# A change to a kernel

A Trainium2 kernel in Tile for eight cores. Each change is traced through the code before it is run; then its result is given, and at the end why.

## The reference

~~~python
import jax, jax.numpy as jnp
from jax import lax
import numpy as np
D_MODEL = 1024
BATCH = 1
SEQ = 1024
DEPTH = 1
CHUNK = 64
N_MEM = 256
HGRN_HEADS = 4
HGRN_DK = 128
HGRN_DV = 128
HGRN_QK = HGRN_HEADS * HGRN_DK
HGRN_WIDTH = HGRN_HEADS * HGRN_DV
SB_HEADS = 8
SB_HEAD_DIM = 64
SB_WIDTH = SB_HEADS * SB_HEAD_DIM
SB_BLOCK = 128
XATTN_HEADS = 4
XATTN_HEAD_DIM = D_MODEL // XATTN_HEADS
D_FF = ((8 * D_MODEL // 3 + 255) // 256) * 256
EPS = 1e-6
IN_SIZES = (HGRN_QK, HGRN_QK, HGRN_WIDTH, HGRN_WIDTH, SB_WIDTH, SB_WIDTH, SB_WIDTH)
IN_OFFSETS = tuple(int(v) for v in np.cumsum(IN_SIZES)[:-1])
D_IN = int(sum(IN_SIZES))
kernel_name = 'hybrid_hgrn2_stickbreaking_xattn_block'
def rms_norm(x, gain):
    xf = x.astype(jnp.float32)
    y = xf * lax.rsqrt(jnp.mean(xf * xf, axis=-1, keepdims=True) + EPS)
    return (y * gain.astype(jnp.float32)).astype(x.dtype)
def hgrn2_mixer(q, f_pre, i, g, lb, norm_gain):
    B, T, _ = q.shape
    nc = T // CHUNK
    f32 = jnp.float32
    lbf = lb.astype(f32)
    q = jax.nn.silu(q.astype(f32))
    f = lbf + (1.0 - lbf) * jax.nn.sigmoid(f_pre.astype(f32))
    k = 1.0 - f
    log_f = jnp.log(f)
    def to_chunks(t, d):
        return t.reshape(B, nc, CHUNK, HGRN_HEADS, d).transpose(1, 0, 3, 2, 4)
    qc = to_chunks(q, HGRN_DK)
    kc = to_chunks(k, HGRN_DK)
    lfc = to_chunks(log_f, HGRN_DK)
    vc = to_chunks(i.astype(f32), HGRN_DV)
    tri = jnp.tril(jnp.ones((CHUNK, CHUNK), dtype=bool))[:, :, None]
    def step(S, xs):
        q_c, k_c, lf_c, v_c = xs
        b = jnp.cumsum(lf_c, axis=-2)
        diff = b[:, :, :, None, :] - b[:, :, None, :, :]
        decay = jnp.where(tri, jnp.exp(jnp.where(tri, diff, 0.0)), 0.0)
        scores = jnp.einsum('bhtd,bhsd,bhtsd->bhts', q_c, k_c, decay)
        o = (jnp.einsum('bhts,bhsv->bhtv', scores, v_c)
             + jnp.einsum('bhtd,bhdv->bhtv', q_c * jnp.exp(b), S))
        b_last = b[:, :, -1:, :]
        S = (jnp.exp(b_last[:, :, 0, :])[..., None] * S
             + jnp.einsum('bhsd,bhsv->bhdv', k_c * jnp.exp(b_last - b), v_c))
        return S, o
    S0 = jnp.zeros((B, HGRN_HEADS, HGRN_DK, HGRN_DV), f32)
    _, o = lax.scan(step, S0, (qc, kc, lfc, vc))
    o = o.transpose(1, 0, 3, 2, 4).reshape(B, T, HGRN_HEADS, HGRN_DV)
    o = rms_norm(o, norm_gain.reshape(HGRN_HEADS, HGRN_DV)).reshape(B, T, HGRN_WIDTH)
    return (o * jax.nn.silu(g.astype(f32))).astype(g.dtype)
def stick_breaking_mixer(q, k, v):
    B, T, _ = q.shape
    f32 = jnp.float32
    nq = T // SB_BLOCK
    scale = SB_HEAD_DIM ** -0.5
    qh = q.astype(f32).reshape(B, T, SB_HEADS, SB_HEAD_DIM).transpose(0, 2, 1, 3)
    kh = k.astype(f32).reshape(B, T, SB_HEADS, SB_HEAD_DIM).transpose(0, 2, 1, 3)
    vh = v.astype(f32).reshape(B, T, SB_HEADS, SB_HEAD_DIM).transpose(0, 2, 1, 3)
    qb = qh.reshape(B, SB_HEADS, nq, SB_BLOCK, SB_HEAD_DIM).transpose(2, 0, 1, 3, 4)
    key_pos = jnp.arange(T)
    def block(args):
        q_blk, blk = args
        z = jnp.einsum('bhqd,bhkd->bhqk', q_blk, kh) * scale
        q_pos = blk * SB_BLOCK + jnp.arange(SB_BLOCK)
        causal = key_pos[None, :] < q_pos[:, None]
        log_rest = jnp.where(causal, jax.nn.log_sigmoid(-z), 0.0)
        between = lax.cumsum(log_rest, axis=3, reverse=True) - log_rest
        log_a = jax.nn.log_sigmoid(z) + between
        a = jnp.where(causal, jnp.exp(log_a), 0.0)
        return jnp.einsum('bhqk,bhkd->bhqd', a, vh)
    o = lax.map(block, (qb, jnp.arange(nq)))
    o = o.transpose(1, 0, 3, 2, 4).reshape(B, T, SB_WIDTH)
    return o.astype(q.dtype)
def cross_attention(h, m, w_q, w_kv, w_o):
    B, T, _ = h.shape
    f32 = jnp.float32
    q = (h @ w_q).reshape(B, T, XATTN_HEADS, XATTN_HEAD_DIM)
    k, v = jnp.split(m @ w_kv, 2, axis=-1)
    k = k.reshape(B, N_MEM, XATTN_HEADS, XATTN_HEAD_DIM)
    v = v.reshape(B, N_MEM, XATTN_HEADS, XATTN_HEAD_DIM)
    s = jnp.einsum('bthd,bnhd->bhtn', q.astype(f32), k.astype(f32)) * (XATTN_HEAD_DIM ** -0.5)
    p = jax.nn.softmax(s, axis=-1)
    o = jnp.einsum('bhtn,bnhd->bthd', p, v.astype(f32)).reshape(B, T, D_MODEL)
    return o.astype(h.dtype) @ w_o
def swiglu(h, w_in, w_out):
    gate, up = jnp.split(h @ w_in, 2, axis=-1)
    return (jax.nn.silu(gate) * up) @ w_out
def setup_float32(seed: int = 0) -> dict:
    key = jax.random.key(0)
    ks = jax.random.split(key, 20)
    def w(k, shape, fan_in):
        return jax.random.normal(k, shape, jnp.float32) * fan_in ** -0.5
    def gain(k, shape):
        return 1.0 + 0.02 * jax.random.normal(k, shape, jnp.float32)
    return dict(
        x=jax.random.normal(ks[0], (BATCH, SEQ, D_MODEL), jnp.float32),
        mem=jax.random.normal(ks[1], (BATCH, N_MEM, D_MODEL), jnp.float32),
        g_mix=gain(ks[2], (DEPTH, D_MODEL)),
        w_in=w(ks[3], (DEPTH, D_MODEL, D_IN), D_MODEL),
        lb_table=0.5 * jax.random.normal(ks[4], (DEPTH + 1, HGRN_QK), jnp.float32),
        g_hgrn=gain(ks[5], (DEPTH, HGRN_WIDTH)),
        w_gate=w(ks[6], (DEPTH, D_MODEL, 2 * D_MODEL), D_MODEL),
        w_proj_a=w(ks[7], (DEPTH, HGRN_WIDTH, D_MODEL), HGRN_WIDTH),
        w_proj_b=w(ks[8], (DEPTH, SB_WIDTH, D_MODEL), SB_WIDTH),
        w_out=w(ks[9], (DEPTH, D_MODEL, D_MODEL), D_MODEL),
        g_xattn=gain(ks[10], (DEPTH, D_MODEL)),
        g_mem=gain(ks[11], (DEPTH, D_MODEL)),
        w_xq=w(ks[12], (DEPTH, D_MODEL, D_MODEL), D_MODEL),
        w_xkv=w(ks[13], (DEPTH, D_MODEL, 2 * D_MODEL), D_MODEL),
        w_xo=w(ks[14], (DEPTH, D_MODEL, D_MODEL), D_MODEL),
        g_ffn=gain(ks[15], (DEPTH, D_MODEL)),
        w_ffn_in=w(ks[16], (DEPTH, D_MODEL, 2 * D_FF), D_MODEL),
        w_ffn_out=w(ks[17], (DEPTH, D_FF, D_MODEL), D_FF),
        g_final=gain(ks[18], (D_MODEL,)),
    )
def reference_float32(x, mem, g_mix, w_in, lb_table, g_hgrn, w_gate, w_proj_a, w_proj_b, w_out,
              g_xattn, g_mem, w_xq, w_xkv, w_xo, g_ffn, w_ffn_in, w_ffn_out, g_final):
    lb_all = jnp.cumsum(jax.nn.softmax(lb_table.astype(jnp.float32), axis=0), axis=0)
    for l in range(DEPTH):
        h = rms_norm(x, g_mix[l])
        q_a, f_a, i_a, o_a, q_b, k_b, v_b = jnp.split(h @ w_in[l], IN_OFFSETS, axis=-1)
        y_a = hgrn2_mixer(q_a, f_a, i_a, o_a, lb_all[l], g_hgrn[l])
        y_b = stick_breaking_mixer(q_b, k_b, v_b)
        gate_a, gate_b = jnp.split(jax.nn.sigmoid(h @ w_gate[l]), 2, axis=-1)
        merged = gate_a * (y_a @ w_proj_a[l]) + gate_b * (y_b @ w_proj_b[l])
        x = x + merged @ w_out[l]
        x = x + cross_attention(rms_norm(x, g_xattn[l]), rms_norm(mem, g_mem[l]),
                                w_xq[l], w_xkv[l], w_xo[l])
        x = x + swiglu(rms_norm(x, g_ffn[l]), w_ffn_in[l], w_ffn_out[l])
    return rms_norm(x, g_final)
_drawn_inputs = setup_float32
def setup_float32(seed=0):
    import zlib
    import numpy as np
    out = dict(_drawn_inputs(seed))
    spreads = {}
    factors = {'g_mix': 4.231,
     'lb_table': 2.915,
     'g_hgrn': 8.0,
     'g_xattn': 8.0,
     'g_mem': 8.0,
     'g_ffn': 14.431,
     'g_final': 8.453}
    for name, (base, spread) in spreads.items():
        noise = np.random.default_rng([zlib.crc32(name.encode()), seed]).standard_normal(out[name].shape)
        drawn = base * np.exp(spread * noise) if base else spread * noise
        out[name] = __import__('jax').numpy.asarray(drawn.astype(out[name].dtype))
    for name, factor in factors.items():
        out[name] = (out[name] * factor).astype(out[name].dtype)
    return out
def setup_inputs():
    return {k: jnp.asarray(v).astype(jnp.bfloat16) for k, v in setup_float32(0).items()}
def reference(**inputs):
    out = reference_float32(**{k: v.astype(jnp.float32) for k, v in inputs.items()})
    return jax.tree.map(lambda v: v.astype(jnp.bfloat16), out)
~~~

## The kernel

This version passes the check below. Parts that the changes do not touch are left out, as marked.

~~~python
import numpy as np
from concourse import mybir
import concourse.bass as bass
from concourse.libnrt import PhysicalAddress, get_dma_mask_from_physical, logical_to_physical_core_id
BF = mybir.dt.bfloat16
HF = mybir.dt.float16
F32 = mybir.dt.float32
U16 = mybir.dt.uint16
AF = mybir.ActivationFunctionType
ALU = mybir.AluOpType
AX = mybir.AxisListType
RG = [list(range(8))]
EPS = 1e-6
CORES = ("core_a", "core_b", "hbm")
def input_shard_spec():
    return {"w_gate": (None, None, CORES)}
def _consts():
    i = np.arange(128)
    eye = (i[:, None] == i[None, :]).astype(np.float32)
    later = -(i[:, None] >= i[None, :]).astype(np.float32)
    neg = -np.ones((128, 128), np.float32)
    pos = np.ones((128, 128), np.float32)
# ... lines 23 to 25 left out
    masks = []
# ... lines 27 to 32 left out
def kernel(tc, ins, outs):
# ... lines 34 to 36 left out
    V, S, G, T = nc.vector, nc.scalar, nc.gpsimd, nc.tensor
# ... lines 38 to 41 left out
    def load(out, in_, eng=None, depth=4):
        d = (eng or nc.sync).dma_start(out=out, in_=in_)
        if len(window) >= depth:
            tc.add_manual_dep(d.ins, window[-depth].ins.name, sync_dep, reason="prefetch window")
        window.append(d)
        return d
    def after(a, b):
        tc.add_manual_dep(a.ins, b.ins.name, order_dep, reason="order")
        return a
# ... lines 51 to 55 left out
    ):
        rot = tc.sbuf_pool(name="rot", bufs=2)
        rp = rot.__enter__()
        def bank():
            return pp.tile([128, 512], F32, name="bank", tag="bank")
        def zbank():
            return pq.tile([128, 512], F32, name="zbank", tag="z")
        tables = []
        def table(*prev):
            t = S.preload_act_table_set("natural_log_exp_and_others")
            for p in prev:
                after(t, p)
            tables.append(t)
        def after_table(a):
            return after(a, tables[-1])
        table()
        def at(name, shape, dt, off):
            return wp.tile(shape, dt, name=name, offset=off)
        def c4(ap):
            return ap.rearrange("p (c t) -> p c t", t=128)
        x_sb = []
        xin = ins["x"][0]
        wi = ins["w_in"][0].rearrange("(k p) n -> p k n", p=128)
        def load_x(j):
            t = at("x%d" % j, [128, 1024], BF, 2048 * j)
            x_sb.append(t)
            return load(t[:], xin[j * 128:(j + 1) * 128, :], depth=8)
        def load_rows(w, nm, step):
            v = ins[nm][0].rearrange("(k p) n -> p k n", p=128)
            for k in range(0, v.shape[1], step):
                load(w[:, k:k + step, :], v[:, k:k + step, :])
        cb = kp.tile([128, 768], HF, name="cb")
        ident, later, neg, _, strict, fill = (cb[:, i * 128:(i + 1) * 128] for i in range(6))
        idb = kp.tile([128, 128], BF, name="idb")
        gr = kp.tile([32, 128], BF, name="gr")
        lr = kp.tile([2, 128], BF, name="lr")
        oneb = kp.tile([128, 128], BF, name="oneb")
# ... lines 93 to 97 left out
        def load_gain(i):
            nm = ("g_mix", "g_xattn", "g_mem", "g_ffn")[i]
            nc.sync.dma_start(out=gr[8 * i:8 * i + 8, :], in_=ins[nm][0].rearrange("(k p) -> k p", p=128))
        pid = nc.partition_id()
# ... lines 102 to 121 left out
        ghb = kp.tile([128, 128], BF, name="ghb")
        load(ghb[:], ins["g_hgrn"][0:1, bass.ds(head * 128, 128)].to_broadcast([128, 128]))
        cm = kp.tile([128, 1024], U16, name="cm")
        load(cm[:], cm_d[:])
        eps = kp.tile([128, 1], F32, name="eps")
        V.memset(eps[:], EPS)
        ones32 = kp.tile([128, 128], F32, name="ones32")
        V.memset(ones32[:], 1.0)
        pos_t = kp.tile([128, 128], HF, name="pos_t")
        V.memset(pos_t[:], 1.0)
        pos = pos_t[:]
        zo = kp.tile([128, 2], F32, name="zo")
        V.memset(zo[:, 0:1], 0.0)
        V.memset(zo[:, 1:2], 1.0)
        jm = kp.tile([128, 1], F32, name="jm")
        V.tensor_copy(jm[:], zo[:, bass.ds(half, 1)])
        ss = kp.tile([128, 10], F32, name="ss")
        rs = kp.tile([128, 10], F32, name="rs")
        V.memset(ss[:], 0.0)
        gain = kp.tile([128, 34], F32, name="gain")
        g_mix, g_xat, g_mem, g_ffn = (gain[:, 8 * i:8 * i + 8] for i in range(4))
        lbm = kp.tile([128, 1], F32, name="lbm")
        lbe = kp.tile([128, 2], F32, name="lbe")
        lbs = kp.tile([128, 1], F32, name="lbs")
        lb2 = kp.tile([128, 2], F32, name="lb2")
        nom = kp.tile([128, 1], F32, name="nom")
        gx16 = kp.tile([128, 8], F32, name="gx16")
        rs_own = kp.tile([128, 4], F32, name="rs_own")
        lb0, lb1 = lb2[:, 0:1], lb2[:, 1:2]
        def exchange(dst, src, pattern, repeat=False, stream=None):
            with tc.collective(replica_groups=RG, shared_outs=[dst], sems=1, stream=stream) as cc:
                (recv,) = cc.sems
                kw = {"repeat": pattern} if repeat else {"rearrange": pattern}
                inc = cc.remote_dma_broadcast_einops(dst, src, remote_sem=recv, **kw)
                cc.wait_inc(recv, inc, acquire=[dst])
                return cc.last_trigger
        A2A = "R p S f -> S p R f"
        ALL = "R p f -> S p R f"
# ... lines 160 to 166 left out
        vv = at("vv", [128, 8, 64], HF, 76288)
        def scaled(dst, src, eng, g=None):
            g = g_mix if g is None else g
            return eng.tensor_tensor(dst, src, g.unsqueeze(2).to_broadcast(list(dst.shape)), op=ALU.mult)
        def turn(j):
            for g2 in range(2):
                tp = (pp if g2 else pq).tile([128, 4, 128], BF, name="tp", tag="bank" if g2 else "z")
                for k in range(4):
                    T.transpose(tp[:, k, :], x_sb[j][:, (g2 * 4 + k) * 128:(g2 * 4 + k + 1) * 128], idb[:])
                dst = hT[:, g2 * 4:g2 * 4 + 4, j * 128:(j + 1) * 128]
                if g2 == 0 or j in (5, 7):
                    V.tensor_copy(dst, tp[:])
                else:
                    S.activation(dst, tp[:], AF.Copy)
        gram = [None, None]
        def squares(j, eng):
            if eng is T:
                if j < 2:
                    gram[j] = pp.tile([128, 2, 128], F32, name="gram", tag="bank")
# ... lines 186 to 189 left out
                gd = rp.tile([128, 128], F32, name="gd", tag="sqc")
                V.scalar_tensor_tensor(gd[:], g_, 1.0, idb[:], op0=ALU.mult, op1=ALU.mult, accum_out=ss[:, j:j + 1])
            elif eng is S:
                sq = rp.tile([128, 1024], BF, name="sq", tag="hx")
                S.activation(sq[:], x_sb[j][:], AF.Square, accum_out=ss[:, j:j + 1])
            else:
                sq = rp.tile([128, 1024], BF, name="sqd", tag="sqd", bufs=1)
# ... lines 197 to 199 left out
        def rs_a(h4):
            c = slice(h4 * 4, h4 * 4 + 4)
            after_table(S.activation(rs[:, c], ss[:, c], AF.Ln, scale=1.0 / 1024, bias=eps[:]))
            r_ = S.activation(rs[:, c], rs[:, c], AF.Exp, scale=-0.5)
            dgs[h4] = rp.tile([128, 4, 128], HF, name="dg", tag="ma")
            V.tensor_tensor(dgs[h4][:], idb[:].unsqueeze(1).to_broadcast([128, 4, 128]),
                            rs[:, c].unsqueeze(2).to_broadcast([128, 4, 128]), op=ALU.mult)
            return r_
        def rs_b(h4):
            rb = bank()
            T.matmul(rb[:], pos, dgs[h4][:].rearrange("p a t -> p (a t)"), start=True, stop=True)
            S.activation(rsb[:, h4 * 512:h4 * 512 + 512], rb[:], AF.Copy)
        def sb_qk(hf):
            c = slice(hf * 512, hf * 512 + 512)
            qk = zbank()
            for k in range(8):
                T.matmul(qk[:], ws2[:, k, 0:128], hT[:, k, c], start=(k == 0), stop=(k == 7))
            return qk
        def qk_out(hf, qk):
            c = slice(hf * 512, hf * 512 + 512)
            V.scalar_tensor_tensor(qT[:, c], qk[0:64, :], 0.125, rsb[0:64, c], op0=ALU.mult, op1=ALU.mult)
            V.tensor_tensor(kT[:, c], qk[64:128, :], rsb[64:128, c], op=ALU.mult)
        def sb_v(hf):
            vb = zbank()
            for j in range(4):
                for k in range(8):
                    T.matmul(vb[:, j * 64:(j + 1) * 64], hT[:, k, (hf * 4 + j) * 128:(hf * 4 + j + 1) * 128],
                             ws2[:, k, 128:192], start=(k == 0), stop=(k == 7))
            return vb
        def v_out(hf, vb):
            V.tensor_tensor(vv[:, hf * 4:hf * 4 + 4, :], vb[:, 0:256].rearrange("p (j d) -> p j d", d=64),
                            rs[:, hf * 4:hf * 4 + 4].unsqueeze(2).to_broadcast([128, 4, 64]), op=ALU.mult)
        snd_g = kp.tile([128, 8, 2, 128], HF, name="snd_g", tag="x2")
        gbs = {}
        def gates(hf, i, k0=0, k1=8):
            gb = gbs[hf, i] = gbs.get((hf, i)) or bank()
            for k in range(k0, k1):
                T.matmul(gb[:], wg2[:, k, i * 128:(i + 1) * 128], hT[:, k, hf * 512:hf * 512 + 512],
                         start=(k == 0), stop=(k == 7))
        def gates_out(hf, i):
            S.activation(snd_g[:, hf * 4:hf * 4 + 4, i, :], c4(gbs[hf, i][:]), AF.Copy)
        EN = mybir.EngineType
# ... lines 242 to 246 left out
        gp = pq.tile([128, 34], BF, name="gp", tag="z")
# ... lines 248 to 300 left out
        fp, qp, ip = bank(), bank(), bank()
        def h_cols(dst, i):
            for k in range(8):
                T.matmul(dst[:], wh2[i][:, k, :], hT[:, k, bass.ds(half * 512, 512)], start=(k == 0), stop=(k == 7))
        def h_rows(dst, i):
            for c in range(4):
                h_rows_of(dst, i, c)
        def h_rows_of(dst, i, c):
            for k in range(8):
                T.matmul(dst[:, c * 128:(c + 1) * 128], hT[:, k, bass.ds(half * 512 + c * 128, 128)], wh2[i][:, k, :],
                         start=(k == 0), stop=(k == 7))
# ... lines 312 to 333 left out
        def soft(fn, *deps):
            for d_ in (last_rs, lbx):
                after(fn, d_)
            softs.append(fn)
        def piece(n):
            kb, hf, q0, q1 = order[n]
            W = q1 - q0
# ... lines 341 to 353 left out
        def running(n):
            kb, hf, q0, q1, W, diag, lbf, old = pieces[n]
            if old is None or kb == 0:
                return
            t = sums[n]
            o0 = old[1] - q0
            V.tensor_tensor(t[:, o0:W], lbf[:, o0:W], old[0][:], op=ALU.add)
            if o0:
                V.tensor_copy(t[:, 0:o0], lbf[:, 0:o0])
        sums = {}
        def piece_(n):
            piece(n)
            sums[n] = tot[order[n][1]][0] if order[n][0] > 0 else None
# ... lines 367 to 395 left out
        A = at("A", [128, 4, 128], HF, 12288)
# ... lines 397 to 406 left out
        def t_f32(name):
            if name == "dv0":
                return at(name, [128, 512], F32, 109056)
            if name == "dl":
                return at(name, [128, 512], F32, 102912)
            return wp.tile([128, 512], F32, name=name, tag="dl", bufs=3, offset=49152)
        def t_hf(name):
            return wp.tile([128, 512], HF, name=name, tag="el", bufs=5, offset=2048)
        dvs, evs, zts, sps = {}, {}, {}, {}
        MS = (64, 32, 16, 8, 4, 2, 1, 0)
        def pairs(ap, m):
            return c4(ap).rearrange("p c (n two m) -> p c n two m", two=2, m=m)
        def diffs(li, E):
            m = MS[li]
            dvs[li] = t_f32("dv" if li else "dv0")
            b5 = b[:].rearrange("p (n two m) -> p n two m", two=2, m=m)
            d5 = dvs[li][:].rearrange("p (n two m) -> p n two m", two=2, m=m)
            ref = b5[:, :, 0, m - 1:m].to_broadcast([128, 256 // m, m])
            E.tensor_tensor(d5[:, :, 0, :], ref, b5[:, :, 0, :], op=ALU.subtract)
            E.tensor_tensor(d5[:, :, 1, :], b5[:, :, 1, :], ref, op=ALU.subtract)
        def decays(li):
            evs[li] = t_hf("ev")
            after_table(S.activation(evs[li][:], dvs[li][:], AF.Exp))
        def operands(li):
            m = MS[li]
            zts[li] = wp.tile([128, 512], HF, name="zt", tag="zt", bufs=2, offset=13312)
            for i0, o in ((0, kh), (1, qh)):
                V.tensor_tensor(pairs(zts[li][:], m)[:, :, :, i0, :], pairs(evs[li][:], m)[:, :, :, i0, :],
                                o[:].rearrange("p c (n two m) -> p c n two m", two=2, m=m)[:, :, :, i0, :], op=ALU.mult)
        def level(li):
            sps[li] = bank()
            for c in range(4):
                cc_ = slice(c * 128, (c + 1) * 128)
                l_, r_ = (zts[li][:, cc_], zts[li][:, cc_]) if MS[li] else (kh[:, c, :], qh[:, c, :])
                T.matmul(sps[li][:, cc_], l_, r_, start=True, stop=True)
        def keep_level(li):
            if li < 2:
                m = MS[li]
                for r in range(0, 128, 2 * m):
                    S.copy(A[r:r + m, :, r + m:r + 2 * m], c4(sps[li][:])[r:r + m, :, r + m:r + 2 * m])
                return
            mk = cm[:, li * 128:(li + 1) * 128].unsqueeze(1).to_broadcast([128, 4, 128])
            V.copy_predicated(A[:], mk, c4(sps[li][:]))
# ... lines 450 to 453 left out
        def logits(n):
            kb, hf, q0, q1, W, diag, lbf, old = pieces[n]
            pz = pzs[n] = zbank()
            T.matmul(pz[:, 0:W], kT[:, kb * 128:(kb + 1) * 128], qT[:, q0:q1], start=True, stop=False)
            if old is not None:
                T.matmul(pz[:, old[1] - q0:W], neg, old[0][:], start=False, stop=False, skip_group_check=True)
            if diag:
                T.matmul(pz[:, 0:128], ident, fill, start=False, stop=False, skip_group_check=True)
            T.matmul(pz[:, 0:W], later, lbf[:], start=False, stop=True)
        def weights(n):
            W = pieces[n][4]
            aws[n] = wp.tile([128, 512], HF, name="aw", tag="aw", bufs=2, offset=119136)
            exps.append(after_table(S.activation(aws[n][:, 0:W], pzs[n][:, 0:W], AF.Exp)))
        def values(n):
            kb, hf, q0, q1, W, diag, lbf, old = pieces[n]
            T.matmul(oacc[hf][0:64, q0 - 512 * hf:q1 - 512 * hf], vv[:, kb, :], aws[n][:, 0:W],
                     start=first[hf], stop=(kb == 0), skip_group_check=True)
            first[hf] = False
# ... lines 472 to 508 left out
        tk2 = pp.tile([128, 4, 128], HF, name="tk2", tag="bank")
# ... lines 510 to 561 left out
        gate = kp.tile([128, 16, 128], HF, name="gate")
# ... lines 563 to 569 left out
        xT = kp.tile([128, 8, 128], BF, name="xT")
# ... lines 571 to 598 left out
        oss = kp.tile([128, 4], F32, name="oss")
        ors = kp.tile([128, 4], F32, name="ors")
        for c in range(4):
            osq = rp.tile([128, 128], BF, name="osq", tag="osq")
# ... lines 603 to 615 left out
        ty = pp.tile([128, 4, 128], HF, name="ty", tag="bank")
# ... lines 617 to 628 left out
        mT = kp.tile([128, 8, 256], BF, name="mT")
        for a in range(2):
            for g2 in range(2):
                tm = (pp if g2 else pq).tile([128, 4, 128], BF, name="tm", tag="bank" if g2 else "z")
# ... lines 633 to 635 left out
        for a in range(2):
            sq = rp.tile([128, 1024], BF, name="sq", tag="hx")
# ... lines 638 to 643 left out
        rs_row = kp.tile([128, 128], HF, name="rs_row")
        V.tensor_copy(rs_row[:], rsb[:, bass.ds(pid * 128, 128)])
        def gate_in(a):
            gv = gate[:, a * 8:a * 8 + 8, :]
            V.tensor_tensor(gv, gv, rs_row[:].unsqueeze(1).to_broadcast([128, 8, 128]), op=ALU.mult)
        dgm = rp.tile([128, 2, 128], HF, name="dgm", tag="ma")
# ... lines 650 to 663 left out
        rcv_yb = kp.tile([64, 8, 128], HF, name="rcv_yb", tag="t4")
        yb_sent = exchange(rcv_yb[:], snd_yb[:], A2A, stream="yb")
        yaT = kp.tile([128, 4, 128], HF, name="yaT")
# ... lines 667 to 674 left out
        def load_in(u, off):
            n = min(4, 22 - 4 * u)
            wi_ = at("f_in%d" % u, [128, 8, 2, n * 128], BF, off)
            st_ = 2 if u < 2 else 4
            for b_ in range(2):
                for k in range(0, 8, st_):
                    load(wi_[:, k:k + st_, b_, :], fv[:, k:k + st_, b_, u * 512:u * 512 + n * 128])
            ffn.append([n, wi_, None])
        def load_out(u, off):
            n = ffn[u][0]
            wo_ = ffn[u][2] = at("f_out%d" % u, [128, n, 1024], BF, off)
            for i in range(n):
                d = load(wo_[:, i, :], fo[:, 4 * u + i, :])
                if u == 0 and i == 0:
                    tc.add_manual_dep(d.ins, yb_sent.ins.name, sync_dep, reason="exchange first")
# ... lines 690 to 693 left out
        rsm = rp.tile([128, 256], F32, name="rsm", tag="sqc")
# ... lines 695 to 702 left out
        snd_kv = kp.tile([128, 512], HF, name="snd_kv")
# ... lines 704 to 707 left out
        def gate_on(a):
            gv = gate[:, a * 8:a * 8 + 8, :]
            sg = S.activation(gv, gv, AF.Sigmoid)
            after(sg, sig_table)
            return sg
# ... lines 713 to 715 left out
        ybT = kp.tile([128, 4, 128], HF, name="ybT")
# ... lines 717 to 732 left out
        mT2 = rp.tile([128, 8, 128], HF, name="mT2", tag="mT2", bufs=1)
        mb = rp.tile([128, 8, 128], HF, name="mb", tag="mb", bufs=1)
        for g2, sl, p in proj(w_pa, 4, yaT):
            V.tensor_tensor(mb[:, sl, :], p, gate[:, sl, :], op=ALU.mult)
        for g2, sl, p in proj(w_pb, 4, ybT):
            ma = rp.tile([128, 4, 128], HF, name="ma", tag="ma")
            V.tensor_tensor(ma[:], p, gate[:, 8 + g2 * 4:12 + g2 * 4, :], op=ALU.mult)
            V.tensor_tensor(mT2[:, sl, :], ma[:], mb[:, sl, :], op=ALU.add)
        for k in range(4, 8):
            V.tensor_scalar_mul(w_qv[:, k, :], w_q[:, k, :], gx16[:, k:k + 1])
# ... lines 743 to 745 left out
        class Norm:
            def __init__(self, column=False):
                self.ssp = zbank()
                self.n = 1 if column else 128
                self.rs = rp.tile([128, self.n], F32, name="rsc", tag="rsc%d" % self.n)
                self.sq = []
            def square(self, xs):
                sq = rp.tile([128, 4, 128], BF, name="sqc", tag="sqc")
                S.activation(sq[:], xs, AF.Square)
                self.sq.append(sq)
            def total(self):
                for i in range(8):
                    sq = self.sq[i // 4][:, i % 4, :]
                    l_, r_ = (sq, pos[:, 0:1]) if self.n == 1 else (pos, sq)
                    T.matmul(self.ssp[:, 0:self.n], l_, r_, start=(i == 0), stop=(i == 7))
                after_table(S.activation(self.rs[:], self.ssp[:, 0:self.n], AF.Ln, scale=1.0 / 1024, bias=eps[:]))
                after_table(S.activation(self.rs[:], self.rs[:], AF.Exp, scale=-0.5))
            def all(self, n):
                return self.rs[:].unsqueeze(1).to_broadcast([128, n, 128])
        def residual(src, old, oldg, g, x_, xg_, nrm):
            for g2, sl, p in src:
                for i in range(4):
                    n = g2 * 4 + i
                    V.scalar_tensor_tensor(xg_[:, n, :], p[:, i, :], g[:, n:n + 1], oldg[:, n, :], op0=ALU.mult, op1=ALU.add)
                V.tensor_tensor(x_[:, sl, :], p, old[:, sl, :], op=ALU.add)
                nrm.square(x_[:, sl, :])
        x1h = kp.tile([128, 8, 128], HF, name="x1h", tag="t2")
        n2 = Norm(True)
        for g2, sl, p in proj(w_o, 8, mT2):
            V.tensor_tensor(x1h[:, sl, :], p, xT[:, sl, :], op=ALU.add)
            n2.square(x1h[:, sl, :])
        x1f = kp.tile([128, 8, 128], F32, name="x1f", tag="xg")
        G.tensor_tensor(x1f[:], x1h[:], g_ffn.unsqueeze(2).to_broadcast([128, 8, 128]), op=ALU.mult)
        qx = at("qx", [128, 8, 128], HF, 4096)
        pr = rp.tile([128, 4, 256], HF, name="pr", tag="mT2", bufs=1)
        mx = kp.tile([128, 4], F32, name="mx")
        sm = kp.tile([128, 4], F32, name="sm")
        pT = kp.tile([128, 4, 2, 128], HF, name="pT", tag="t4")
        oT = at("oT", [128, 8, 128], HF, 6144)
        qbk = {}
        scs = []
        def part(bk, w, rhs, g2, kh_, ns=range(4)):
            for n in ns:
                for k in range(kh_ * 4, kh_ * 4 + 4):
                    T.matmul(bk[g2][:, n * 128:(n + 1) * 128], w[:, k, (g2 * 4 + n) * 128:(g2 * 4 + n + 1) * 128],
                             rhs[:, k, :], start=(k == 0 and n == 0), stop=(k == 7), skip_group_check=True)
        def q_out(hd):
            m_ = slice(hd * 2, hd * 2 + 2)
            (V.tensor_copy if hd % 2 else S.copy)(qx[:, m_, :], c4(qbk[hd][:])[:, 0:2, :])
        def query(hd, kh_):
            if kh_ == 0:
                qbk[hd] = zbank()
            for n in range(2):
                for k in range(kh_ * 4, kh_ * 4 + 4):
                    T.matmul(qbk[hd][:, n * 128:(n + 1) * 128], w_qv[:, k, (hd * 2 + n) * 128:(hd * 2 + n + 1) * 128],
                             x1h[:, k, :], start=(k == 0 and n == 0), stop=(k == 7), skip_group_check=True)
        def score(hd):
            scs.append((zbank if hd == 1 else bank)())
            sc = scs[hd][:, 0:256]
            for kk in range(2):
                T.matmul(sc, qx[:, 2 * hd + kk, :], kv[:, 2 * hd + kk, 0:256], start=(kk == 0), stop=(kk == 1))
        def divide(hd):
            h1 = slice(hd, hd + 1)
            V.reciprocal(sm[:, h1], sm[:, h1])
            V.tensor_scalar_mul(pr[:, hd, :], pr[:, hd, :], sm[:, h1])
        def turn_back(g2):
            tpp = pq.tile([128, 4, 128], HF, name="tpp", tag="z")
            for i in range(2):
                for nb in range(2):
                    T.transpose(tpp[:, i * 2 + nb, :], pr[:, g2 * 2 + i, nb * 128:(nb + 1) * 128], ident)
            (S.copy if g2 else V.tensor_copy)(pT[:, g2 * 2:g2 * 2 + 2, :, :].rearrange("p a b t -> p (a b) t"), tpp[:])
        def heads_out(g2):
            op4 = bank()
            for i in range(4):
                mm = g2 * 4 + i
                for nb in range(2):
                    T.matmul(op4[:, i * 128:(i + 1) * 128], kv[:, mm, 256 + nb * 128:384 + nb * 128], pT[:, mm // 2, nb, :],
                             start=(nb == 0), stop=(nb == 1))
            V.tensor_copy(oT[:, g2 * 4:g2 * 4 + 4, :], c4(op4[:]))
        def peak(hd):
            h1 = slice(hd, hd + 1)
            V.tensor_reduce(mx[:, h1], scs[hd][:, 0:256], axis=AX.X, op=ALU.max,
                            negate=True)
            V.tensor_scalar_mul(mx[:, h1], mx[:, h1], n2.rs[:])
        def spread(hd):
            h1 = slice(hd, hd + 1)
            after_table(S.activation(pr[:, hd, :], scs[hd][:, 0:256], AF.Exp, bias=mx[:, h1],
                                     scale=n2.rs[:], accum_out=sm[:, h1]))
        lo, hi = (0, 1), (2, 3)
        query(0, 0)
        query(1, 0)
        query(0, 1)
        q_out(0)
        query(1, 1)
        n2.total()
        score(0)
        q_out(1)
        peak(0)
        spread(0)
        query(2, 0)
        score(1)
        peak(1)
        spread(1)
        divide(0)
        query(2, 1)
        q_out(2)
        query(3, 0)
        score(2)
        divide(1)
        query(3, 1)
        turn_back(0)
        q_out(3)
        peak(2)
        spread(2)
        score(3)
        peak(3)
        spread(3)
        heads_out(0)
        divide(2)
        divide(3)
        load_in(2, 139264)
        load_out(2, 122880)
        xbk = [zbank(), zbank()]
        part(xbk, w_xo, oT, 0, 0)
        turn_back(1)
        part(xbk, w_xo, oT, 1, 0, (0, 1))
        heads_out(1)
        part(xbk, w_xo, oT, 1, 0, (2, 3))
        def xo_out():
            for g2 in range(2):
                part(xbk, w_xo, oT, g2, 1)
                yield g2, slice(g2 * 4, g2 * 4 + 4), c4(xbk[g2][:])
        load_in(3, 32768)
        load_out(3, 131072)
        load_in(4, 72192)
        x2g = kp.tile([128, 8, 128], HF, name="x2g")
        x2b = kp.tile([128, 8, 128], HF, name="x2b", tag="x2")
        n3 = Norm()
        residual(xo_out(), x1h, x1f, g_ffn, x2b, x2g, n3)
        load_in(5, 16384)
        load_out(4, 8192)
        load_out(5, 65536)
        gfb = kp.tile([128, 1024], BF, name="gfb")
        load(gfb[:], ins["g_final"][:].unsqueeze(0).to_broadcast([128, 1024]))
        h3 = kp.tile([128, 8, 128], HF, name="h3", tag="t4")
        yacc = [zbank(), zbank()]
        gbk, hids = {}, {}
        def f_in(u, steps):
            n, wi_, _ = ffn[u]
            if u not in gbk:
                gbk[u] = (bank(), zbank())
            for kk, bsel in steps:
                dst = gbk[u][bsel]
                for i in range(n):
                    for k in range(kk * 4, kk * 4 + 4):
                        T.matmul(dst[:, i * 128:(i + 1) * 128], wi_[:, k, bsel, i * 128:(i + 1) * 128],
                                 (x2g if u == 0 else h3)[:, k, :], start=(k == 0 and i == 0), stop=(k == 7),
                                 skip_group_check=True)
        def glu(u):
            w_ = ffn[u][0] * 128
            gb, ub = gbk[u]
            sl_ = rp.tile([128, 512], HF, name="silu", tag="silu")
            hids[u] = rp.tile([128, 512], BF, name="hid", tag="hid")
            if u == 0:
                gsc = rp.tile([128, 512], F32, name="gsc", tag="hx")
                usc = rp.tile([128, 512], F32, name="usc", tag="hx")
                V.tensor_tensor(c4(gsc[:]), c4(gb[:]), n3.all(4), op=ALU.mult)
                V.tensor_tensor(c4(usc[:]), c4(ub[:]), n3.all(4), op=ALU.mult)
                gb, ub = gsc, usc
            silu = S.activation(sl_[:, 0:w_], gb[:, 0:w_], AF.Silu)
            V.tensor_tensor(hids[u][:, 0:w_], sl_[:, 0:w_], ub[:, 0:w_], op=ALU.mult)
            return silu
        def f_out(u):
            n, _, wo_ = ffn[u]
            for c in range(2):
                for i in range(n):
                    T.matmul(yacc[c][:], hids[u][:, i * 128:(i + 1) * 128], wo_[:, i, c * 512:(c + 1) * 512],
                             start=False, stop=(u == 5 and i == n - 1), skip_group_check=True)
        f_in(0, ((0, 0), (0, 1), (1, 0)))
        n3.total()
        f_in(0, ((1, 1),))
        for g2 in range(2):
            sl = slice(g2 * 4, g2 * 4 + 4)
            V.tensor_tensor(h3[:, sl, :], x2g[:, sl, :], n3.all(4), op=ALU.mult)
        for k in range(8):
            T.matmul(yacc[k // 4][:, k % 4 * 128:(k % 4 + 1) * 128], x2b[:, k, :], ident, start=(k % 4 == 0), stop=False,
                     skip_group_check=True)
        glu(0)
        every = [wp.tile([128, 7, w_], BF, name="every%d" % c, offset=49152 + o_)
                 for c, (w_, o_) in enumerate(((256, 0), (256, 3584), (512, 7168)))]
        straight = ((0, 0), (1, 0), (0, 1), (1, 1))
        for u in range(1, 6):
            f_in(u, straight)
            last_silu = glu(u)
            f_out(u - 1)
        f_out(5)
        for e in every:
            G.memset(e[:], 0.0)
        table(last_silu)
        fss = kp.tile([128, 2], F32, name="fss")
        frs = kp.tile([128, 1], F32, name="frs")
        feps = kp.tile([128, 1], F32, name="feps")
        for c in range(2):
            fsq = rp.tile([128, 512], BF, name="fsq", tag="sqc")
            S.activation(fsq[:], yacc[c][:], AF.Square, accum_out=fss[:, c:c + 1])
        V.tensor_scalar(feps[:], fss[:, 0:1], 1.0 / 1024, EPS, op0=ALU.mult, op1=ALU.add)
        after_table(S.activation(frs[:], fss[:, 1:2], AF.Ln, scale=1.0 / 1024, bias=feps[:]))
        after_table(S.activation(frs[:], frs[:], AF.Exp, scale=-0.5))
        out_v = outs[0][0].rearrange("(r p) d -> p r d", p=128)
        yos, cols = [], [slice(0, 256), slice(256, 512), slice(512, 1024)]
        for c, cs in enumerate(cols):
            w_ = cs.stop - cs.start
            yo = kp.tile([128, w_], BF, name="yo%d" % c, tag="yo%d" % c)
            lo_ = cs.start % 512
            V.scalar_tensor_tensor(yo[:], yacc[cs.start // 512][:, lo_:lo_ + w_], frs[:], gfb[:, cs], op0=ALU.mult,
                                   op1=ALU.mult)
            yos.append(yo)
        with tc.collective(replica_groups=RG, shared_outs=[e[:] for e in every], sems=3, stream="out") as cc:
            for arm in tc.SwitchCoreId([mybir.EngineType.Pool]):
                rank = arm.logical % 8
                first_ = arm.logical - rank
                to = [logical_to_physical_core_id(first_ + r, arm.node_id_4, trn_type="TRN2") for r in range(8)]
                masks = [get_dma_mask_from_physical(to[r], to[0]) for r in range(8)]
                if rank:
                    pa = PhysicalAddress.from_phys(to[0])
                    for c in range(3):
                        cc.remote_dma(every[c][:, rank - 1, :], yos[c][:], remote_sem=cc.sems[c], pid=pa.pnc,
                                      routing_id=pa.rid, dma_engine_mask=masks[rank])
                else:
                    cc.wait_entry_barrier(synchronizes=[e[:] for e in every])
                    for c in range(3):
                        cc.wait_inc(cc.sems[c], sum(m.bit_count() for m in masks[1:]), acquire=[every[c][:]])
        for c in range(3):
            nc.sync.dma_start(out=out_v[:, 0, cols[c]], in_=yos[c][:])
        for c in range(3):
            nc.sync.dma_start(out=out_v[:, 1:8, cols[c]], in_=every[c][:])
        hand.__exit__(None, None, None)
        rot.__exit__(None, None, None)
~~~

## The check

Each version is built for the chip and then run in the instruction-level simulator with its race detector on. The run must end, and the outputs must be finite and agree with the reference within bounds. A version can fail by a data race, a semaphore race, a deadlock, NaN or inf, wrong values, a read of memory that it has not written, or a refusal by the build. The simulator fills memory that was never written with NaN and refuses most reads of bytes that still belong to an earlier tile. Tile gives a tile its slot at its first write; tiles of one tag take their slots in the order in which the code first writes them, while other ready work may be reordered; a deadlock over slots is found when the kernel is built.

## Change 1, to the kernel above

~~~diff
--- before.py
+++ after.py
@@ -791,7 +791,7 @@
                              rhs[:, k, :], start=(k == 0 and n == 0), stop=(k == 7), skip_group_check=True)
         def q_out(hd):
             m_ = slice(hd * 2, hd * 2 + 2)
-            (V.tensor_copy if hd % 2 else S.copy)(qx[:, m_, :], c4(qbk[hd][:])[:, 0:2, :])
+            (S.copy if hd == 3 else V.tensor_copy)(qx[:, m_, :], c4(qbk[hd][:])[:, 0:2, :])
         def query(hd, kh_):
             if kh_ == 0:
                 qbk[hd] = zbank()
@@ -813,7 +813,7 @@
             for i in range(2):
                 for nb in range(2):
                     T.transpose(tpp[:, i * 2 + nb, :], pr[:, g2 * 2 + i, nb * 128:(nb + 1) * 128], ident)
-            (S.copy if g2 else V.tensor_copy)(pT[:, g2 * 2:g2 * 2 + 2, :, :].rearrange("p a b t -> p (a b) t"), tpp[:])
+            (V.tensor_copy if g2 else S.copy)(pT[:, g2 * 2:g2 * 2 + 2, :, :].rearrange("p a b t -> p (a b) t"), tpp[:])
         def heads_out(g2):
             op4 = bank()
             for i in range(4):
@@ -821,7 +821,7 @@
                 for nb in range(2):
                     T.matmul(op4[:, i * 128:(i + 1) * 128], kv[:, mm, 256 + nb * 128:384 + nb * 128], pT[:, mm // 2, nb, :],
                              start=(nb == 0), stop=(nb == 1))
-            V.tensor_copy(oT[:, g2 * 4:g2 * 4 + 4, :], c4(op4[:]))
+            (V.tensor_copy if g2 else S.copy)(oT[:, g2 * 4:g2 * 4 + 4, :], c4(op4[:]))
         def peak(hd):
             h1 = slice(hd, hd + 1)
             V.tensor_reduce(mx[:, h1], scs[hd][:, 0:256], axis=AX.X, op=ALU.max,
@@ -836,29 +836,29 @@
         query(1, 0)
         query(0, 1)
         q_out(0)
+        n2.total()
         query(1, 1)
-        n2.total()
+        q_out(1)
         score(0)
-        q_out(1)
         peak(0)
         spread(0)
         query(2, 0)
         score(1)
         peak(1)
-        spread(1)
-        divide(0)
         query(2, 1)
         q_out(2)
+        spread(1)
         query(3, 0)
+        query(3, 1)
+        q_out(3)
+        divide(0)
+        divide(1)
         score(2)
-        divide(1)
-        query(3, 1)
         turn_back(0)
-        q_out(3)
         peak(2)
-        spread(2)
         score(3)
         peak(3)
+        spread(2)
         spread(3)
         heads_out(0)
         divide(2)
@@ -866,8 +866,8 @@
         load_in(2, 139264)
         load_out(2, 122880)
         xbk = [zbank(), zbank()]
+        turn_back(1)
         part(xbk, w_xo, oT, 0, 0)
-        turn_back(1)
         part(xbk, w_xo, oT, 1, 0, (0, 1))
         heads_out(1)
         part(xbk, w_xo, oT, 1, 0, (2, 3))
@@ -888,7 +888,8 @@
         gfb = kp.tile([128, 1024], BF, name="gfb")
         load(gfb[:], ins["g_final"][:].unsqueeze(0).to_broadcast([128, 1024]))
         h3 = kp.tile([128, 8, 128], HF, name="h3", tag="t4")
-        yacc = [zbank(), zbank()]
+        yacc = [zbank(), zbank(), zbank(), bank()]
+        cols = [slice(0, 512), slice(512, 768), slice(768, 896), slice(896, 1024)]
         gbk, hids = {}, {}
         def f_in(u, steps):
             n, wi_, _ = ffn[u]
@@ -905,7 +906,7 @@
             w_ = ffn[u][0] * 128
             gb, ub = gbk[u]
             sl_ = rp.tile([128, 512], HF, name="silu", tag="silu")
-            hids[u] = rp.tile([128, 512], BF, name="hid", tag="hid")
+            hids[u] = rp.tile([128, 512], BF, name="hid", tag="hid", bufs=3)
             if u == 0:
                 gsc = rp.tile([128, 512], F32, name="gsc", tag="hx")
                 usc = rp.tile([128, 512], F32, name="usc", tag="hx")
@@ -915,11 +916,12 @@
             silu = S.activation(sl_[:, 0:w_], gb[:, 0:w_], AF.Silu)
             V.tensor_tensor(hids[u][:, 0:w_], sl_[:, 0:w_], ub[:, 0:w_], op=ALU.mult)
             return silu
-        def f_out(u):
+        def f_out(u, cs=range(4)):
             n, _, wo_ = ffn[u]
-            for c in range(2):
+            for c in cs:
+                w_ = cols[c].stop - cols[c].start
                 for i in range(n):
-                    T.matmul(yacc[c][:], hids[u][:, i * 128:(i + 1) * 128], wo_[:, i, c * 512:(c + 1) * 512],
+                    T.matmul(yacc[c][:, 0:w_], hids[u][:, i * 128:(i + 1) * 128], wo_[:, i, cols[c]],
                              start=False, stop=(u == 5 and i == n - 1), skip_group_check=True)
         f_in(0, ((0, 0), (0, 1), (1, 0)))
         n3.total()
@@ -928,39 +930,42 @@
             sl = slice(g2 * 4, g2 * 4 + 4)
             V.tensor_tensor(h3[:, sl, :], x2g[:, sl, :], n3.all(4), op=ALU.mult)
         for k in range(8):
-            T.matmul(yacc[k // 4][:, k % 4 * 128:(k % 4 + 1) * 128], x2b[:, k, :], ident, start=(k % 4 == 0), stop=False,
-                     skip_group_check=True)
+            c = (0, 0, 0, 0, 1, 1, 2, 3)[k]
+            o_ = k * 128 - cols[c].start
+            T.matmul(yacc[c][:, o_:o_ + 128], x2b[:, k, :], ident, start=(o_ == 0), stop=False, skip_group_check=True)
         glu(0)
-        every = [wp.tile([128, 7, w_], BF, name="every%d" % c, offset=49152 + o_)
-                 for c, (w_, o_) in enumerate(((256, 0), (256, 3584), (512, 7168)))]
+        every = at("every", [128, 7, 1032], HF, 49152)
+        G.memset(every[:], 0.0)
         straight = ((0, 0), (1, 0), (0, 1), (1, 1))
+        late = 3
         for u in range(1, 6):
             f_in(u, straight)
             last_silu = glu(u)
-            f_out(u - 1)
-        f_out(5)
-        for e in every:
-            G.memset(e[:], 0.0)
+            if u <= late:
+                f_out(u - 1)
         table(last_silu)
-        fss = kp.tile([128, 2], F32, name="fss")
-        frs = kp.tile([128, 1], F32, name="frs")
-        feps = kp.tile([128, 1], F32, name="feps")
-        for c in range(2):
+        pay = [at("pay%d" % i, [128, w_], HF, 113152 + o_) for i, (w_, o_) in enumerate(((512, 0), (256, 1024), (264, 1536)))]
+        psum = pay[2][:, 256:264].bitcast(F32)
+        def leave(c):
+            w_ = cols[c].stop - cols[c].start
             fsq = rp.tile([128, 512], BF, name="fsq", tag="sqc")
-            S.activation(fsq[:], yacc[c][:], AF.Square, accum_out=fss[:, c:c + 1])
-        V.tensor_scalar(feps[:], fss[:, 0:1], 1.0 / 1024, EPS, op0=ALU.mult, op1=ALU.add)
-        after_table(S.activation(frs[:], fss[:, 1:2], AF.Ln, scale=1.0 / 1024, bias=feps[:]))
-        after_table(S.activation(frs[:], frs[:], AF.Exp, scale=-0.5))
+            S.activation(fsq[:, 0:w_], yacc[c][:, 0:w_], AF.Square, accum_out=psum[:, c:c + 1])
+            dst = pay[min(c, 2)][:, 128:256] if c == 3 else pay[c][:, 0:w_]
+            V.tensor_tensor(dst, yacc[c][:, 0:w_], gfb[:, cols[c]], op=ALU.mult)
+        for c in range(4):
+            for u in range(late, 6):
+                f_out(u, (c,))
+            leave(c)
+        ftot = kp.tile([128, 8], F32, name="ftot")
+        frs = kp.tile([128, 8], F32, name="frs")
         out_v = outs[0][0].rearrange("(r p) d -> p r d", p=128)
-        yos, cols = [], [slice(0, 256), slice(256, 512), slice(512, 1024)]
-        for c, cs in enumerate(cols):
-            w_ = cs.stop - cs.start
-            yo = kp.tile([128, w_], BF, name="yo%d" % c, tag="yo%d" % c)
-            lo_ = cs.start % 512
-            V.scalar_tensor_tensor(yo[:], yacc[cs.start // 512][:, lo_:lo_ + w_], frs[:], gfb[:, cs], op0=ALU.mult,
-                                   op1=ALU.mult)
-            yos.append(yo)
-        with tc.collective(replica_groups=RG, shared_outs=[e[:] for e in every], sems=3, stream="out") as cc:
+        yof = at("yof", [128, 8, 1024], BF, 88576)
+        def scales(c, src):
+            V.tensor_reduce(ftot[:, c], src, axis=AX.X, op=ALU.add)
+            after_table(S.activation(frs[:, c], ftot[:, c], AF.Ln, scale=1.0 / 1024, bias=eps[:]))
+            after_table(S.activation(frs[:, c], frs[:, c], AF.Exp, scale=-0.5))
+        with tc.collective(replica_groups=RG, shared_outs=[every[:]], sems=1, stream="out") as cc:
+            (recv,) = cc.sems
             for arm in tc.SwitchCoreId([mybir.EngineType.Pool]):
                 rank = arm.logical % 8
                 first_ = arm.logical - rank
@@ -968,16 +973,23 @@
                 masks = [get_dma_mask_from_physical(to[r], to[0]) for r in range(8)]
                 if rank:
                     pa = PhysicalAddress.from_phys(to[0])
-                    for c in range(3):
-                        cc.remote_dma(every[c][:, rank - 1, :], yos[c][:], remote_sem=cc.sems[c], pid=pa.pnc,
+                    for c, (a, b_) in enumerate(((0, 512), (512, 768), (768, 1032))):
+                        cc.remote_dma(every[:, rank - 1, a:b_], pay[c][:], remote_sem=recv, pid=pa.pnc,
                                       routing_id=pa.rid, dma_engine_mask=masks[rank])
                 else:
-                    cc.wait_entry_barrier(synchronizes=[e[:] for e in every])
-                    for c in range(3):
-                        cc.wait_inc(cc.sems[c], sum(m.bit_count() for m in masks[1:]), acquire=[every[c][:]])
-        for c in range(3):
-            nc.sync.dma_start(out=out_v[:, 0, cols[c]], in_=yos[c][:])
-        for c in range(3):
-            nc.sync.dma_start(out=out_v[:, 1:8, cols[c]], in_=every[c][:])
+                    cc.wait_entry_barrier(synchronizes=[every[:]])
+                    cc.wait_inc(recv, 3 * sum(m.bit_count() for m in masks[1:]), acquire=[every[:]])
+        scales(slice(0, 1), psum)
+        for c, (a, b_) in enumerate(((0, 512), (512, 768), (768, 1024))):
+            V.tensor_scalar_mul(yof[:, 0, a:b_], pay[c][:, 0:b_ - a], frs[:, 0:1])
+        nc.sync.dma_start(out=out_v[:, 0, :], in_=yof[:, 0, :])
+        scales(slice(1, 8), every[:, :, 1024:1032].bitcast(F32))
+        for r in range(1, 8):
+            if r in (2, 5):
+                S.activation(yof[:, r, :], every[:, r - 1, 0:1024], AF.Copy, scale=frs[:, r:r + 1])
+            else:
+                V.tensor_scalar_mul(yof[:, r, :], every[:, r - 1, 0:1024], frs[:, r:r + 1])
+        for r in (1, 3, 2, 4, 6, 5, 7):
+            nc.sync.dma_start(out=out_v[:, r, :], in_=yof[:, r, :])
         hand.__exit__(None, None, None)
         rot.__exit__(None, None, None)
~~~

### Trace

1. Hunks in order.
- `q_out`: the copying engine for `qx` changes; hd 3 goes to ScalarE, the rest to VectorE.
- `turn_back` and `heads_out`: the engines for `pT` and `oT` change.
- The attention sequence is reordered, with `n2.total()` earlier and `spread`, `divide` later. It touches tag `z` (`qbk`, `n2.ssp`, `scs[1]`, `tpp`) and tag `bank`.
- `turn_back(1)` moves ahead of the first `part`.
- `yacc` becomes four banks (three `z`, one `bank`), with column slices 512, 256, 128, 128.
- `hid` gets `bufs=3`. `f_out` takes column subsets.
- The residual preload is re-indexed. `every` becomes one HF tile of 7 x 1032, with its memset moved up.
- `f_out` for u = 3..5 is postponed and run per column group. `pay`, `psum`, `leave`, `scales`, `yof`, `ftot` are new.
- The collective uses one semaphore and one shared output. The normalisation moves after the receive.

2. Engine swaps. `(S.copy if hd == 3 else V.tensor_copy)` reads PSUM fp32 and writes SBUF HF, and both engines may do that. `turn_back` reads an HF PSUM tile, and the Trainium skill allows PSUM reads of any dtype at element alignment. Nothing goes to GpSimd. This closes.

3. Can the attention order starve tag `z`? First writes run `qbk[0]`, `qbk[1]`, `n2.ssp`, `qbk[2]`, `scs[1]`, `qbk[3]`, `tpp`.
- `q_out(0)` comes before `n2.total()`, so `qbk[0]` is free by then.
- At `score(1)` the live tiles are `qbk[2]` and the new score, because `q_out(1)` has been written and `ssp` is drained by its Ln.
- `spread(1)` drains `scs[1]` before `query(3, 0)`. `q_out(3)` comes before `turn_back(0)`.
Every release is written ahead of the allocation that may need it, with at most three live.

4. Values in that order. `peak(0)` reads `n2.rs`, written by `n2.total()` above it. `score(0)` reads `qx` groups 0 and 1, written by `q_out(0)`. `turn_back(0)` needs `pr` 0 and 1 after `divide(0)` and `divide(1)`, and both now follow `spread(1)`. `spread(2)` runs after `score(3)`, so `scs[2]` and `scs[3]` hold two `bank` slots together; `scs[0]` was released by `spread(0)`. `heads_out(0)` writes `oT` before `part(xbk, w_xo, oT, 0, 0)`. No reader precedes its writer.

5. `turn_back(1)` first writes `tpp` before `xbk[0]`, although `xbk` was declared earlier. Slots go by first write, so the order is `tpp`, `xbk[0]`, `xbk[1]`, and `tpp` is drained by its own copy.

6. Does `yacc` exceed the banks? The `z` first writes are `gbk[0][1]`, `n3.ssp`, `yacc[0]`, `yacc[1]`, `yacc[2]`. `n3.ssp` is released by its Ln before the preload. Just before `glu(0)` the live `z` tiles are `gbk[0][1]` and three accumulators: four. Then `glu(0)` drains `gbk[0][1]` into `usc` and frees its slot, so `f_in(1)` needs no fifth; the same holds for u = 2..5, always with `glu(u-1)` written earlier. So `z` needs exactly four slots. The pool counts are in the left-out lines 51 to 55. With eight banks, a 4 + 4 split fits; a `z` of three would deadlock over slots. Tag `bank` needs `yacc[3]` plus one or two gate banks, three at most. This stays a risk resting on an unseen number.

7. Preload indices. For k = 0..3: c = 0, o_ = 0, 128, 256, 384. For k = 4, 5: c = 1, o_ = 0, 128. For k = 6: c = 2, o_ = 768 - 768 = 0. For k = 7: c = 3, o_ = 896 - 896 = 0. `start=(o_ == 0)` clears each bank's bits once, on its first matmul; k = 1 finds its columns' bits clear and overwrites, as the Trainium skill's PSUM page describes. Later `f_out` matmuls find the bits set and add. Widths 512 + 256 + 128 + 128 = 1024 cover every column.

8. `hid` slots. The loop runs `f_out(0)`, `f_out(1)`, `f_out(2)` at u = 1, 2, 3. `glu(3)` reuses the slot of hid 0, `glu(4)` that of hid 1, `glu(5)` that of hid 2; each is already read. Hids 3, 4, 5 remain, which is three. The tail `for u in range(late, 6)` runs 3, 4, 5 per c, and `stop` falls on u = 5. Each u contributes once to each column. The tag grows by 1024 bytes, while `yo0` to `yo2` (512 + 512 + 1024) disappear.

9. Fixed offsets.
- `every`: 7 x 1032 x 2 = 14448 bytes, 49152 to 63600. `f_in3` ends at 49152 and `f_out5` starts at 65536.
- `pay`: 113152 to 113152 + 1536 + 528 = 115216; `f_out2` starts at 122880.
- `yof`: 88576 + 16384 = 104960; `f_in4` ends at exactly 88576.
Blocks 0 and 1 have unseen offsets. `yof` and `pay` are first written after `f_out(2)`, when both blocks are finished. `every` is now first written before `f_in(1)`; if `f_in1`, `f_out0` or `f_out1` lay at 49152, the early memset would have to wait for their last use. The printed lines neither show nor exclude that. The old code already declared `every` at this point of the program.

10. `leave`. `psum` is `pay[2][:, 256:264]` seen as fp32, four columns at byte 512, aligned. Column c is written by `accum_out` for c = 0..3; the removed `fss` had no memset either, so the accumulator overwrites. Destinations: c = 2 to columns 0..127, c = 3 to 128..255, so all of `pay[2]` is written before it is sent. ScalarE and VectorE both read the bank of `yacc[c]`; Tile serialises same-bank pairs of two engines within a tensor, and the next `f_out` writes another bank.

11. Does the unnormalised HF payload overflow? With g_ffn near 14.4, gate and up have a spread near 14.4, silu(gate)*up about 147, and the output about 147. Five or six spreads times a final gain near 8.5 is about 8000, below HF's 65504.

12. Do fp32 sums carried in an HF tile raise NaN? The low half-words of `psum` can form HF NaN patterns, but `remote_dma` is a same-dtype copy, and only the fp32 view `every[:, :, 1024:1032].bitcast(F32)` reads them. As HF, VectorE and ScalarE read `every` over 0:1024 alone. A finite check on DMA bytes by dtype would object; nothing printed indicates one.

13. The semaphore. Each sender issues three DMAs on `recv`, each worth its mask's bit count. Rank 0 waits for `3 * sum(m.bit_count() for m in masks[1:])`, the grand total, so no partial set meets it. The pieces 0:512, 512:768, 768:1032 match the `pay` widths 512, 256, 264. The memset precedes the collective, and `wait_entry_barrier(synchronizes=[every[:]])` remains.

14. Normalisation. `tensor_reduce` takes [128,4] to [128,1] and [128,7,4] to [128,7]; the row step of 2064 bytes is a whole number of fp32. On other ranks `every` is zero, so Ln(eps) is finite. `frs` is a [P,1] fp32 scalar, used as the `scale` of a Copy and by `tensor_scalar_mul`. `yof[:, r]` takes `every[:, r-1]`, matching the sender's `rank - 1`. Row 0 comes from the local `pay`. All eight rows are stored once.

15. Weighing. No fault is certain. The riskiest new accesses are the third `z` accumulator, closed by `glu(u)` draining its up bank before `f_in(u+1)` if `z` has four slots, and the early memset of `every`. Next comes the fp32 sum in HF bytes, read only through `bitcast(F32)`. The arithmetic, indices and semaphore totals agree, so a pass is forecast.

Verdict before the run: it passes the check (chance of passing: 70 in 100).

### Result

The version produced NaN or inf.

~~~text
concourse.bass_interp.WorkerFailure: Worker process crashed during simulation: 2 (exit code 1), 6 (exit code 1), 7 (exit code 1)
Worker 2 raised bass_rust.NonfiniteError: pay2_2068 has 14 nan elements, 0.04142992424242424%
(The other workers' errors are in this exception's `raised`, and on stderr.)
~~~

## Trying a fix

Step 12 found it: worker 2's 14 elements are 0.0414 % of 128 x 264, the whole of `pay[2]`. Its HF send includes `psum`. F32 views of source and destination close it; HF data stays checked where every rank reads `pay[2]` into `yof`.

~~~diff
--- before.py
+++ after.py
@@ -975,5 +975,8 @@
                     pa = PhysicalAddress.from_phys(to[0])
                     for c, (a, b_) in enumerate(((0, 512), (512, 768), (768, 1032))):
-                        cc.remote_dma(every[:, rank - 1, a:b_], pay[c][:], remote_sem=recv, pid=pa.pnc,
+                        there, here = every[:, rank - 1, a:b_], pay[c][:]
+                        if c == 2:
+                            there, here = there.bitcast(F32), here.bitcast(F32)
+                        cc.remote_dma(there, here, remote_sem=recv, pid=pa.pnc,
                                       routing_id=pa.rid, dma_engine_mask=masks[rank])
                 else:
~~~

As F32 the piece holds true sums and pairs of finite HF values, whose high half never reaches an F32 NaN exponent. Byte offset 1536, row step 2064 and piece size 528 all divide by four, and the semaphore total is unchanged. What remains is a finite check that might go by the tile's declared dtype, on the send or on `every`, and a value or race fault so far hidden. A pass is more likely than not. Chance of passing: 77 in 100.

The patched version passed the check.

The pass confirms that the F32 view at the send satisfies the check, although both tiles stay declared HF. No run tested the destination's view alone, and the patched version was not run on a chip. The patch moves the same bytes to the same places, so it quiets the check and changes no value. It gives up the HF check at that send. The try says that the reads into `yof` keep that check, but no run shows that such a read is checked; what the code shows is that a NaN in columns 0 to 255 of `pay[2]` would still be carried into `yof`, which is then stored.

## Why change 1 failed

The simulator judges the bytes of a DMA by the dtype of the view that is sent, not by the view that wrote them. The pass bears this out: `pay` and `every` are still HF tiles, and only the views given to `cc.remote_dma` changed.

The low half of an fp32 sum is effectively arbitrary bits. Read as HF, about one in 32 has an all-ones exponent, so 128 x 4 = 512 low halves give about 16 such patterns, mostly NaN.

Before the change nothing mixed the two dtypes. The square sums stayed on their core in the F32 tile `fss`, and the sends carried BF tiles through BF views.

Only the simulator's checker objects, and nothing printed points to a fault on a chip: source and destination share one dtype, so the Trainium skill's DMA page calls for no cast, and the sums are computed on only through fp32 views. A chip run was not made.

The trace in hindsight. Step 12 met the cause and dismissed it with "nothing printed indicates one". Its claim that only the fp32 view of `every` reads those bytes was false: `cc.remote_dma` read them as HF through `pay[c][:]`, and `scales(slice(0, 1), psum)` reads them through `psum`. The check printed above lists "NaN or inf" as a failure and does not limit it to the outputs.

The printed shapes gave the odds, which made some NaN pattern practically certain. Step 15 instead ranked the third `z` accumulator and the early memset first, and called no fault certain.

The patched version keeps the three `z` accumulators, the `hid` count and the early memset of `every`, so the suspicions of steps 6 and 9 were not the failure. Step 10 checked alignment and coverage of `psum` but not the dtype through which its bytes leave.

To carry over. When a change packs fp32 values into a 16-bit float tile through `bitcast`, look at every view that later moves those bytes and count the half-words that would read as NaN in its dtype, because the simulator checks a DMA by that view. Sending the piece through fp32 views on both sides moves the same bytes without the objection. Finite half-precision data beside the sums raises no new one, but an HF inf there would no longer be caught at the send, because its bits do not form an fp32 inf or NaN.
